# A change to a kernel

A Trainium2 kernel in Tile. Each change is traced through the code before it is run; then its result is given, and at the end why.

## The inputs

From the reference program:

~~~python
D_MODEL = 1024
BATCH = 1
SEQ = 128
DEPTH = 2
DEC_BATCH = 1
DEC_SEQ = 512
PAST_LEN = 128
GRID_W = 64
D_MIX = D_MODEL
A_HEADS = 4
A_QK = 64
A_V = 2 * A_QK
A_WIDTH = A_HEADS * A_V
B_HEADS = 4
B_DK = 64
B_DV = 64
B_WIDTH = B_HEADS * B_DV
B_QKV = B_HEADS * (2 * B_DK + B_DV)
C_HEADS = 4
C_DK = 64
C_DV = 64
C_KEYS = C_HEADS * C_DK
C_WIDTH = C_HEADS * C_DV
SHORT_CONV = 3
DELTA_CHUNK = 64
HGRN_CHUNK = 16
Q_BLOCK = 128
ROPE_BASE = 10000.0
D_FF = ((8 * D_MODEL // 3 + 255) // 256) * 256
ALPHA = (2 * DEPTH) ** 0.25
BETA_INIT = (8 * DEPTH) ** -0.25
LN_EPS = 1e-5
RMS_EPS = 1e-6
IN_SPLITS = (A_HEADS * 2 * A_QK, A_HEADS * 2 * A_QK, A_WIDTH,
             B_QKV, B_WIDTH, 2 * B_HEADS, 2 * B_HEADS,
             C_KEYS, 2 * C_KEYS, C_WIDTH, C_WIDTH)
D_IN = sum(IN_SPLITS)
kernel_name = 'hybrid_diff_delta_hgrn2_dit_step'
~~~

The reference program's inputs, by name, type and shape:

~~~text
x_prompt: float32 [1, 128, 1024]
x_sample: float32 [1, 512, 1024]
cache_attn_k: float32 [1, 2, 128, 4, 128]
cache_attn_v: float32 [1, 2, 128, 4, 128]
state_delta: float32 [1, 2, 2, 4, 64, 64]
state_hgrn: float32 [1, 2, 2, 4, 64, 64]
c: float32 [1, 1024]
c_ctx: float32 [1024]
w_mod: float32 [2, 1024, 6144]
b_mod: float32 [2, 6144]
w_in: float32 [2, 1024, 3856]
conv_w: float32 [2, 3, 768]
delta_a_log: float32 [2, 2, 4]
delta_dt_bias: float32 [2, 2, 4]
delta_norm: float32 [2, 64]
hgrn_lb: float32 [2, 2, 256]
hgrn_norm: float32 [2, 64]
diff_lambda: float32 [2, 4, 64]
diff_norm: float32 [2, 128]
w_out: float32 [2, 1024, 1024]
ln_g: float32 [2, 2, 1024]
ln_b: float32 [2, 2, 1024]
w_ffn_in: float32 [2, 1024, 5632]
w_ffn_out: float32 [2, 2816, 1024]
~~~

## The kernel

This version passes the check below. Parts that the changes do not touch are left out, as marked.

~~~python
import math
from contextlib import ExitStack
import numpy as np
import concourse.bass as bass
import concourse.tile as tile
from concourse import mybir
from concourse._compat import with_exitstack
F32 = mybir.dt.float32
F32R = mybir.dt.float32r
U8 = mybir.dt.uint8
AF = mybir.ActivationFunctionType
ALU = mybir.AluOpType
AX = mybir.AxisListType
PSUM = bass.MemoryType.PSUM
DRAM = bass.MemoryType.DRAM
P = 128
D = 1024
DEPTH = 2
NLAT = 512
NPRO = 128
NTOK = NLAT + NPRO
NT = NTOK // P
# ... lines 23 to 27 left out
HT = NTOK // 2
AH = 4
ALPHA = (2 * DEPTH) ** 0.25
LN_EPS = 1e-5
RMS_EPS = 1e-6
GRID_W = 64
C_AQ, C_AK, C_AV, C_BQKV, C_BG, C_CQ, C_CF, C_CI = 0, 512, 1024, 1536, 2304, 2576, 2832, 3344
NB = 272
# ... lines 36 to 42 stand in the diff
_CONST = {}
def _const_arrays():
    if _CONST:
        return _CONST["f"], _CONST["m"], _CONST["o"]
    r = np.arange(P)[:, None]
    t = np.arange(P)[None, :]
    same = (r // 64) == (t // 64)
    rc = r % 64
    tc = np.arange(64)[None, :]
    parts = {
        "ident": r == t,
        "sel": np.concatenate([r % 32 == 0, r % 32 == 1], 1),
        "bo": np.concatenate([r < 64, r >= 64], 1),
        "identc": rc == tc,
# ... lines 57 to 62 left out
        "mstr": np.concatenate([rc > tc, rc < tc], 1),
        "blk": (rc // 16) == (tc // 16),
        "tri": np.concatenate([((rc // 16) == (tc // 16)) & (rc > tc), ((rc // 16) == (tc // 16)) & (rc < tc)], 1),
        "eye": (r % 16) == np.arange(16)[None, :],
        "minc": np.concatenate([rc <= tc, rc >= tc], 1),
    }
    lv = []
    for b in (16, 32):
        blk = (rc // (2 * b)) == (tc // (2 * b))
        up_r, up_t = (rc // b) % 2, (tc // b) % 2
        lv += [blk & (up_r == 1) & (up_t == 0), blk & (up_r == 0) & (up_t == 1)]
    parts["lvl"] = np.concatenate(lv, 1)
    half, nf = 32, 16
# ... lines 76 to 78 left out
    pos = np.where((d < half)[:, None], (tok // GRID_W)[None, :], (tok % GRID_W)[None, :]).astype(np.float32)
    ang = pos * inv_freq[d % nf][:, None]
    sgn = np.where((d % half) < nf, -1.0, 1.0).astype(np.float32)[:, None]
    parts["cos"] = np.cos(ang)
    parts["sin"] = np.sin(ang) * sgn
    offs, cols, n = {}, [], 0
    for k, a in parts.items():
        a = np.ascontiguousarray(np.broadcast_to(a, (P, a.shape[1])).astype(np.float32))
# ... lines 87 to 93 stand in the diff
    return _CONST["f"], _CONST["m"], _CONST["o"]
@with_exitstack
def tile_trunk(
    ctx: ExitStack,
    tc: tile.TileContext,
    x_prompt, x_sample, cache_attn_k, cache_attn_v, state_delta, state_hgrn, c, c_ctx,
    w_mod, b_mod, w_in, conv_w, delta_a_log, delta_dt_bias, delta_norm, hgrn_lb, hgrn_norm,
    diff_lambda, diff_norm, w_out, ln_g, ln_b, w_ffn_in, w_ffn_out, constf, constm,
    y_prompt, y_sample, new_attn_k, new_attn_v, new_state_delta, new_state_hgrn,
):
# ... lines 104 to 106 left out
    cp = ctx.enter_context(tc.tile_pool(name="cp", bufs=1, side="left"))
    praw = ctx.enter_context(tc.tile_pool(name="praw", bufs=3, side="left"))
    phl = ctx.enter_context(tc.tile_pool(name="phl", bufs=4, side="left"))
    HL = {"seq": [(phl, "hl", 4)], "i": 0}
    dr = ctx.enter_context(tc.tile_pool(name="dr", bufs=1, space=DRAM))
    PS = {}
    psp = ctx.enter_context(tc.tile_pool(name="ps", bufs=1, space=PSUM))
# ... lines 114 to 120 left out
        PSQ["tiles"] = PSQ["pool"].__enter__()
# ... lines 122 to 127 left out
    def ps_next(cls, shape, name):
# ... lines 129 to 131 left out
        pair = t in ("Q", "R")
# ... lines 133 to 135 left out
        ps = (psp if t[0] == "P" else PSQ["tiles"]).tile(shape, F32, tag=f"ps_{t}", name=name)
# ... lines 137 to 139 left out
    def psS(cls, name):
        ps = ps_next(cls, [P, 512], name)
        return ps[:, 0, :] if len(ps.shape) == 3 else ps
    psum_banks(True)
    psum_phase(t=PP2 + RR, m=PP1, x=QQ)
    V, A, G, S = nc.vector, nc.scalar, nc.gpsimd, nc.sync
    def mm(out, lhsT, rhs, start=True, stop=True, **kw):
        nc.tensor.matmul(out, lhsT, rhs, start=start, stop=stop, **kw)
    def tt(eng, out, a, b, op):
        return eng.tensor_tensor(out, a, b, op)
    def bc(ap, axis, n):
        a = ap.unsqueeze(axis)
        sh = list(a.shape)
        sh[axis] = n
        return a.to_broadcast(sh)
    loaded = {}
    def load_consts(pool, first, last):
        names = list(offs)
        names = names[names.index(first):names.index(last) + 1]
        a, b = offs[first][0], offs[last][1]
        t = pool.tile([P, b - a], F32, tag=f"c_{first}", name=f"c_{first}")
# ... lines 161 to 163 left out
    def K(name):
        return loaded[name]
# ... lines 166 to 176 left out
    xT = xTp.tile([P, 2, KT, NTOK], F32R, name="xT0")
# ... lines 178 to 181 left out
    load_consts(cp, "ident", "identc")
    ident = K("ident")
    cm = cp.tile([P, KT, 32], F32, name="cm")
    G.memset(cm, 0.0)
    psc = psS("x", "ps_c")
    nc.tensor.transpose(psc[:, :2 * KT], crow, ident[:2 * KT, :2 * KT])
# ... lines 188 to 190 left out
    prow = cp.tile([NR, P], F32, tag="prow", name="prow")
# ... lines 192 to 196 left out
    pcol = cp.tile([P, NR], F32, name="pcol")
# ... lines 198 to 200 left out
    AFFINE = ((V, V), (G, G))
    SHARED = [(3, 3), 3]
    def raw_unit(src, kt, n):
        raw = praw.tile([P, 1024], F32, tag="raw", name="raw")
        rv = raw[:, :kt * n].rearrange("p (k n) -> p k n", k=kt)
        S.dma_start(rv, src)
# ... lines 207 to 213 left out
    def unit(src, kt, n):
        raw, _ = raw_unit(src, kt, n)
        seq = [x_ for x_ in HL["seq"] for _ in range(x_[2])]
        hp_, tag, n_ = seq[HL["i"] % len(seq)]
        hl = hp_.tile([P, 2, 1024], F32R, tag=tag, bufs=n_, name="hl")
        HL["i"] += 1
        with behind():
            A.copy(hl[:, 0, :kt * n], raw[:, :kt * n])
            tt(V, hl[:, 1, :kt * n], raw[:, :kt * n], hl[:, 0, :kt * n].bitcast(F32), ALU.subtract)
        return hl[:, :, :kt * n].rearrange("p x (k n) -> p x k n", k=kt)
    PASSES = ((0, 0), (0, 1), (1, 0))
    def gemm_Ts(us, xT, name):
        out = [[] for _ in us]
        for h in range(2):
            for j, u in enumerate(us):
                ps = psS("g", f"{name}_{j}_{h}")
                for k in range(KT):
                    for i, (wi, xi) in enumerate(PASSES):
                        mm(ps[:, :320], u[:, wi, k, :], xT[:, xi, k, h * 320:(h + 1) * 320],
# ... lines 233 to 237 left out
    def gemm_N(ps, n, aT, tau, units, first=True, last=True):
        tot = sum(len(ks) for _, ks in units)
        j = 0
        for u, ks in units:
            for i, k in enumerate(ks):
                for q, (wi, xi) in enumerate(PASSES):
                    mm(ps[:, :n], (aT(xi, k) if callable(aT) else aT[:, xi, k])[:, tau * P:(tau + 1) * P], u[:, wi, i, :],
# ... lines 245 to 250 left out
    def bg_units(l):
        return [(rowunit(w_in[l], k0, nk, C_BG, NB), list(range(k0, k0 + nk))) for k0, nk in ((0, 3), (3, 3), (6, 2))]
    xr = ip.tile([P, KT, NTOK], F32, name="xr")
# ... lines 254 to 260 left out
    def load_x(tau):
        xt = ip.tile([P, D], F32, tag="xt", bufs=5, name=f"xt{tau}")
        S.dma_start(xt, xin(0, tau))
        for ka in (0, 4):
            pv = psS("t", f"pti{tau}_{ka}").rearrange("p (b t) -> p b t", t=P)
            for k in range(4):
                nc.tensor.transpose(pv[:, k, :], xt[:, (ka + k) * P:(ka + k + 1) * P], ident)
            o = xr[:, ka:ka + 4, tau * P:(tau + 1) * P]
            if ka:
                V.tensor_copy(o, pv)
            else:
                A.copy(o, pv)
    def piece():
        g, i, pc = pieces.pop(0)
        ps = psS("m", f"psm0_{i}_{g}")
        for k in range(KT):
            mm(ps[32 * (k % 4):32 * (k % 4) + 32, :256], cm[:, k, :], pc[:, k, :], start=(k < 4), stop=(k >= 4))
        ms = ip.tile([P, 256], F32, tag="msi", bufs=2, name=f"msi{g}_{i}")
        V.tensor_copy(ms, ps[:, :256])
        pq = psS("x", f"pmc{g}_{i}")
        for hf in range(2):
            mm(pq[:, 2 * hf:2 * hf + 2], ms[:, hf * P:(hf + 1) * P], K("sel"))
        ks = slice(2 * g, 2 * g + 2)
        V.scalar_tensor_tensor(mcol[:, i, ks], pq[:, :4].rearrange("p (h j) -> p h j", j=2), float(i),
                               bc(bcol[:, i, ks], 2, 2), ALU.add, ALU.add)
        if i == 0:
            for k in range(2 * g, 2 * g + 2):
                for j, cs in enumerate((slice(0, NLAT), slice(NLAT, NTOK))):
# ... lines 289 to 294 left out
    ps0 = psS("x", "ps_par")
    nc.tensor.transpose(ps0[:, :NR], prow, ident[:NR, :NR])
# ... lines 297 to 303 left out
    load_x(4)
    bgu = None
    for g in range(1, 4):
        load_piece(g, 1)
        piece()
        load_piece(g, 0)
# ... lines 310 to 319 stand in the diff
    lbs = cp.tile([P, 2, 2], F32, name="lbs")
    tt(V, lbm, lbx[:, :, 0, :], lbx[:, :, 1, :], ALU.max)
    for l in range(DEPTH):
        tt(V, lbe[:, :, l, :], lbx[:, :, l, :], lbm, ALU.subtract)
    A.activation(lbe, lbe, AF.Exp)
    tt(V, lbs, lbe[:, :, 0, :], lbe[:, :, 1, :], ALU.add)
# ... lines 326 to 328 left out
    lbv = cp.tile([P, DEPTH, 2, 2], F32, name="lbv")
    lbi = cp.tile([P, DEPTH, 2, 2], F32, name="lbi")
# ... lines 331 to 335 left out
    onesj = cp.tile([P, 2, 32], F32, tag="prow", name="onesj")
# ... lines 337 to 339 left out
    nhalf = cp.tile([P, 8], F32, name="nhalf")
    G.memset(nhalf, -0.5)
    prm = []
    for l in range(DEPTH):
        d = {}
        lam_init = 0.8 - 0.6 * math.exp(-0.3 * l)
        dl = cp.tile([P, 2, 2, 64], F32, tag="dl", name=f"dl{l}")
        S.dma_start(dl.rearrange("p a b d -> p (a b d)"),
                    diff_lambda[l].rearrange("f d -> (f d)").partition_broadcast(P))
        pr = cp.tile([P, 2, 64], F32, tag="dlp", name=f"dlp{l}")
        tt(V, pr, dl[:, :, 0, :], dl[:, :, 1, :], ALU.mult)
        sm = cp.tile([P, 2], F32, tag="dls", name=f"dls{l}")
        V.tensor_reduce(sm, pr, axis=AX.X, op=ALU.add)
        A.activation(sm, sm, AF.Exp)
        d["nlam"] = cp.tile([P, 1], F32, name=f"nlam{l}")
        tt(V, d["nlam"], sm[:, 1:2], sm[:, 0:1], ALU.subtract)
        V.tensor_scalar_add(d["nlam"], d["nlam"], -lam_init)
        d["dn"] = cp.tile([P, P], F32, name=f"dn{l}")
        S.dma_start(d["dn"], diff_norm[l].partition_broadcast(P))
        V.tensor_scalar_mul(d["dn"], d["dn"], 1.0 - lam_init)
        for nm, src in (("bn", delta_norm), ("cn", hgrn_norm)):
            d[nm] = cp.tile([P, 64], F32, name=f"{nm}{l}")
            S.dma_start(d[nm], src[l].partition_broadcast(P))
        ga = cp.tile([P, 2, 2, 4], F32, tag="ga", name=f"ga{l}")
# ... lines 364 to 367 left out
        d["ea"] = cp.tile([P, 2, 2, 2], F32, name=f"ea{l}")
        d["dt"] = cp.tile([P, 2, 2, 2], F32, name=f"dt{l}")
        for nm, i in (("ea", 0), ("dt", 1)):
            V.tensor_copy(d[nm], ga[:, i].rearrange("p d (a e) -> p e d a", e=2))
# ... lines 372 to 375 left out
    xs2 = [dr.tile([NTOK, D], F32, name=f"xf_{l}") for l in range(DEPTH - 1)]
    osc = [dr.tile([NTOK, 256], F32, name=f"osc{l}") for l in range(DEPTH)]
    gsc = [dr.tile([NTOK, 512], F32, name=f"gsc{l}") for l in range(DEPTH)]
    vsc = [dr.tile([NTOK, 512], F32, name=f"vsc{l}") for l in range(DEPTH)]
    cqs = [dr.tile([256, NTOK], F32, name=f"cqs{l}") for l in range(DEPTH)]
    cfs = [dr.tile([512, NTOK], F32, name=f"cfs{l}") for l in range(DEPTH)]
    cis = [dr.tile([NTOK, 256], F32, name=f"cis{l}") for l in range(DEPTH)]
    qksc = [dr.tile([2, AH, P, NTOK], F32, name=f"qksc{l}") for l in range(DEPTH)]
    qkhi = [dr.tile([2, AH, P, NLAT], F32, name=f"qkhi{l}") for l in range(DEPTH)]
    bm = cp.tile([P, 256], F32, name="mbias")
    G.memset(bm, 0.0)
    QR = [slice(j, j + 97, 32) for j in range(2)]
    def modulation(l, vecs):
        for i in vecs:
# ... lines 390 to 392 left out
            ps = psS("m", f"psm{l}_{i}")
            for k in range(KT):
                raw, _ = raw_unit(w_mod[l][k * P:(k + 1) * P, i * D:(i + 1) * D].unsqueeze(1), 1, D)
                for g in range(4):
                    mm(ps[32 * g:32 * g + 32, :256], cm[:, k, :], raw[:, g * 256:(g + 1) * 256],
# ... lines 398 to 400 left out
            ms = cp.tile([P, 256], F32, tag="ms", name=f"ms{l}_{i}")
# ... lines 402 to 405 left out
    def rowload(pool, src, tag, t=None):
        if t is None:
            t = pool.tile([P, D], F32, tag=tag, bufs=1, name=tag)
        S.dma_start(t, src.partition_broadcast(P))
# ... lines 410 to 412 left out
    def to_T(src, xT, tau, name, groups=((0, 4), (4, 8)), k0=0, cls="t"):
        for ka, kb in groups:
            nk = kb - ka
            pv = psS(cls, f"{name}_{ka}")[:, :nk * P].rearrange("p (b t) -> p b t", t=P)
            for k in range(nk):
                nc.tensor.transpose(pv[:, k, :], src[:, (ka + k - k0) * P:(ka + k + 1 - k0) * P], ident)
            hi = xT[:, 0, ka:kb, tau * P:(tau + 1) * P]
            last = [A.copy(hi, pv),
                    tt(V, xT[:, 1, ka:kb, tau * P:(tau + 1) * P], pv, hi.bitcast(F32), ALU.subtract)]
        return last
    def affine(l, si, mi, ln, pool, tag, bufs):
# ... lines 424 to 426 left out
        for j in range(2):
            for k, src in enumerate((rows[0][j], rows[1][j], ln_g[ln], ln_b[ln])):
                S.dma_start(v[16 * j:16 * j + 16, k], src if k < 2 else src.rearrange("(q n) -> q n", n=64))
# ... lines 430 to 436 left out
    def affine_rows(pool, l, si, mi, pre=None):
        return [[rowload(pool, modvec(l, i, j), f"{nm}{j}", pre and pre[2 * j + k])
                 for k, (i, nm) in enumerate(((si, "sc"), (mi, "sh")))] for j in range(2)]
    def ln_next(pool, r, st, mv, rs, rows, xT, tau, name, into=None):
# ... lines 441 to 444 left out
        if tau < (SHARED[0][CUR[0]] if name[0] == "a" else SHARED[1]):
# ... lines 446 to 448 left out
            for hf in range(2):
                cs = slice(hf * 512, hf * 512 + 512)
# ... lines 451 to 458 left out
    def ln_rest(r, mv, rs, g, b, dst):
        eng = AFFINE
        V.scalar_tensor_tensor(rs[:, :, 1], mv[:, :, 0], -1.0, rs[:, :, 0], ALU.mult, ALU.mult)
        for tau in range(NT):
            A.activation(r[tau], r[tau], AF.Identity, scale=rs[:, tau, 0:1], bias=rs[:, tau, 1:2])
            em, ea = eng[tau % len(eng)]
# ... lines 465 to 467 left out
    def ln_last(r, st, mv, rs, g, b, tau, dst):
# ... lines 469 to 472 left out
        if n < D:
            V.scalar_tensor_tensor(rs[:, tau, 1:2], mv[:, tau, 0:1], -1.0, rs[:, tau, 0:1], ALU.mult, ALU.mult)
            A.activation(r[:, n:], r[:, n:], AF.Identity, scale=rs[:, tau, 0:1], bias=rs[:, tau, 1:2])
            tt(G, r[:, n:], r[:, n:], g[:, n:], ALU.mult)
            tt(G, r[:, n:], r[:, n:], b[:, n:], ALU.add)
            S.dma_start(dst[:, n:], r[:, n:])
# ... lines 479 to 557 stand in the diff
        kn = key_T(taus[0])
        for i, tau in enumerate(taus):
            x, nxt = X[tau], key_T(taus[i + 1]) if i + 1 < len(taus) else None
            ps = psS("h", f"pha{l}_{tau}")
            pa = ps[:, :256].rearrange("p (h v) -> p h v", v=64)
            for h in range(4):
# ... lines 564 to 570 stand in the diff
        sq = pool.tile([P, 4, 64], F32, tag="hn_sq", bufs=2 if gcol else 1, name=f"sq{name}")
        tt(G, sq, o, o, ALU.mult)
        ss = pool.tile([P, 4], F32, tag="hn_ss", bufs=2, name=f"ss{name}")
        V.tensor_reduce(ss, sq, axis=AX.X, op=ALU.add)
        V.tensor_scalar(ss, ss, 1.0 / 64, RMS_EPS, ALU.mult, ALU.add)
        tt(G, ss, ss, nhalf[:, 0:4], ALU.pow)
        gt = pool.tile([P, 4, 64], F32, tag="hn_g", bufs=2 if gcol else 1, name=f"g{name}")
        S.dma_start(gt.rearrange("p h d -> p (h d)"), gsc[l][tau * P:(tau + 1) * P, gcol:gcol + 256])
# ... lines 579 to 585 stand in the diff
            S.dma_start(Sst[0 if d == 0 else LT - 1][64 * d:64 * d + 64],
                        state_hgrn[0, l, d].rearrange("h k v -> k h v"))
        def out(tau):
            Q, _, _, aT, v = st[tau]
            ps = psS("h", f"pho{l}_{tau}")
# ... lines 591 to 597 stand in the diff
            ready.append((head_norm_out(l, tau, o, 256, hp, f"h{l}_{tau}"), tau))
            turn(HKEEP[l])
        def turn(keep):
# ... lines 601 to 607 stand in the diff
        yield
        for i in range(LT - 1):
            for d in range(2):
                a = i if d == 0 else LT - 1 - i
                b = a + 1 if d == 0 else a - 1
                ds_ = slice(64 * d, 64 * d + 64)
                tt(V, Sst[b][ds_], Sst[a][ds_], bc(st[a][1][ds_], 2, 64), ALU.mult)
                tt(V, Sst[b][ds_], Sst[b][ds_], st[a][2][ds_], ALU.add)
        for tau in range(LT):
            out(tau)
            yield
        turn(0)
    def delta_prep_g(l, bb, dp):
        R = {}
# ... lines 622 to 628 left out
        tt(V, g, bb[:, :, 1, :], bc(prm[l]["dt"].rearrange("p e d a -> p (e d a)"), 1, NT), ALU.add)
# ... lines 630 to 632 left out
        A.activation(t1, t1, AF.Ln, bias=1.0)
        V.tensor_scalar_max(g, g, 0.0)
        tt(V, g, g, t1, ALU.add)
        tt(V, g, g, bc(prm[l]["ea"].rearrange("p e d a -> p (e d a)"), 1, NT), ALU.mult)
        R["g"] = g
        ps = psS("d1", f"pdc{l}")
        pc = ps[:, :4 * NT * 8].rearrange("p (k t j) -> p k t j", k=4, t=NT)
        g5 = g.rearrange("p t (e d a) -> p t e d a", e=2, d=2)
        for k, mats in enumerate((("le", "ge"), ("gt", "lt"))):
            for d in range(2):
                for e in range(2):
                    mm(pc[:, k].rearrange("p t (e d a) -> p t e d a", e=2, d=2)[:, :, e, d, :],
                       K(mats[d]), g5[:, :, e, d, :])
        for k in range(2):
            mm(pc[:, 2 + k], K(f"ch{k}"), g)
# ... lines 648 to 655 left out
    def delta_prep_n(l, cv, R, dp):
        ps = psS("d1", f"pds{l}")
        for tau in range(NT):
            tsl = slice(tau * P, (tau + 1) * P)
            sq = dp.tile([P, 4, P], F32, tag="t2k", bufs=6, name=f"dsq{l}_{tau}")
            A.activation(sq, cv[:, 0:4, tsl], AF.Square)
            for j in range(4):
                mm(ps[:, tau * 8 + 2 * j:tau * 8 + 2 * j + 2], sq[:, j, :], K("bo"))
# ... lines 664 to 671 left out
        A.activation(rn, rt, AF.Exp, scale=-0.5)
# ... lines 673 to 694 left out
    def delta_local(l, taus, cv, R, dp, st, done):
        T = {tau: {} for tau in taus}
        nu = 8 * len(taus)
        def t2k(name, tau):
            return dp.tile([P, 2, 2, 2, 64], F32, tag="t2k", bufs=6, name=f"{name}{l}_{tau}")
        def per_chunk(out, lhs, rhs):
            for j in range(8):
                for c_ in range(2):
                    cs = slice(64 * c_, 64 * c_ + 64)
                    mm(out[cs, j, :], lhs(j)[cs], rhs(j)[cs])
# ... lines 705 to 708 left out
        V.tensor_copy(WA, bc(K("eye"), 1, nu))
        def local(tau, Lc):
            x = T[tau]
            n_ = f"{l}_{tau}"
            gt_ = R["g"][:, tau].rearrange("p (e d a) -> p e d a", e=2, d=2)
            expo = []
            for nm, msk, mats in (("E", "mstr", ("le", "ge")), ("F", "minc", ("gt", "lt"))):
                gm = t2k("gm" + nm, tau)
                mk = K(msk).rearrange("p (d s) -> p d s", d=2)
                for e in range(2):
                    tt(G, gm[:, e], bc(mk, 2, 2), bc(gt_[:, e], 3, 64), ALU.mult)
                ps = psS("d1", f"pd{nm}{n_}")
                pv = ps.rearrange("p (e d x) -> p e d x", e=2, d=2)
                for d in range(2):
                    mm(pv[:, :, d, :], K(mats[d]), gm[:, :, d].rearrange("p e a s -> p e (a s)"))
                y = t2k("x" + nm, tau)
# ... lines 725 to 727 left out
            ps = psB("d2", f"pdkq{n_}")
            pv = ps[:, :, :256].rearrange("p e (a x s) -> p e a x s", a=2, x=2)
            for c_ in range(2):
                csl = slice(tau * P + 64 * c_, tau * P + 64 * c_ + 64)
                for a in range(2):
                    for e in range(2):
                        es = slice(64 * e, 64 * e + 64)
                        mm(pv[64 * c_:64 * c_ + 64, e, a], cv[es, 2 + a, csl], cv[es, a:a + 3:2, csl])
            tt(G, flat(E), flat(E), bc(R["sM"][:, tau], 2, 64), ALU.mult)
            M = st["u"][:, tau]
            mi = K("minc").rearrange("p (d s) -> p d s", d=2)
            AT = st["AT"]
            for e in range(2):
                tt(V, M[:, e], bc(pv[:, e, :, 1, :], 1, 2), E[:, e], ALU.mult)
                tt(G, ET[:, e], ET[:, e], bc(mi, 2, 2), ALU.mult)
                tt(V, AT[:, tau, e], bc(pv[:, e, :, 0, :], 1, 2), ET[:, e], ALU.mult)
            x["M"] = M
            i = taus.index(tau)
            L, Tm = scratch(tau), dp.tile([P, 2, 2, 64], F32, tag="dTm", bufs=1, name=f"dTm{l}_{tau}")
            for dst, d in ((Tm, 1), (L[:, :, 0], 0)):
                tri = K("tri")[:, 64 * d:64 * d + 64].unsqueeze(1).unsqueeze(1).to_broadcast([P, 2, 2, 64])
# ... lines 749 to 751 left out
            V.tensor_reduce(Lc[:, 8 * i:8 * i + 8], flat(L).rearrange("p j (b s) -> p j s b", s=16),
                            axis=AX.X, op=ALU.add)
        lv = K("lvl").rearrange("p (b d s) -> p b d s", b=2, d=2)
        for tau in taus:
# ... lines 756 to 758 left out
        for i in range(1, 15):
# ... lines 760 to 763 left out
            tt(V, rv, rv, bc(LcA[:, :, i], 2, i + 1), ALU.mult)
            tt(V, wv, wv, rv, ALU.subtract)
        for k in range(0, len(taus), 2):
            yield from delta_solve(l, taus[k:k + 2], taus, T, WA, cv, R, dp, st, t2k, per_chunk, scratch, lv)
            done.update(taus[k:k + 2])
    def delta_solve(l, taus, order, T, W, cv, R, dp, st, t2k, per_chunk, scratch, lv):
        for tau in taus:
            x = T[tau]
            i = order.index(tau)
            mb, M = t2k("mb", tau), x["M"]
            for e in range(2):
                tt(G, mb[:, e], M[:, e], bc(lv[:, 0], 2, 2), ALU.mult)
                tt(G, M[:, e], M[:, e], bc(lv[:, 1], 2, 2), ALU.mult)
            x["mb"] = [mb, M]
            W6, WT = scratch(tau), t2k("WT", tau)
            tt(V, flat(W6).rearrange("p j (b s) -> p j b s", s=16), bc(W[:, 8 * i:8 * i + 8], 2, 4),
               bc(K("blk").rearrange("p (b s) -> p b s", s=16), 1, 8), ALU.mult)
            V.transpose(flat1(WT), flat1(W6))
            x["X"], x["Z"] = (WT, W6), (W6, WT)
# ... lines 783 to 785 left out
        for b in range(2):
            for tau in taus:
                x = T[tau]
                ps = psS("d1", f"pdy{b}{l}_{tau}")
                pv = ps.rearrange("p (j s) -> p j s", s=64)
# ... lines 791 to 808 left out
        for tau in taus:
            x = T[tau]
            n_ = f"{l}_{tau}"
            X = of(x["X"])
# ... lines 813 to 816 left out
            kn = st["kn"]
# ... lines 818 to 820 left out
            kb, vb = t2k("kb", tau), t2k("vb", tau)
# ... lines 822 to 826 left out
            pv = ps.rearrange("p (j s) -> p j s", s=64)
# ... lines 828 to 840 left out
        ps = psB("dc", f"pdc{name}")
# ... lines 842 to 855 left out
        for d, (tau, c_, cs) in enumerate(where):
            eb = R["ebl"][cs, tau].rearrange("p (e d a) -> p e d a", e=2, d=2)[:, :, d, :]
            tt(G, kd[cs], st["kn"][cs, tau], bc(eb, 3, 64), ALU.mult)
        for d, (tau, c_, cs) in enumerate(where):
# ... lines 860 to 864 left out
        for d, (tau, c_, cs) in enumerate(where):
# ... lines 866 to 873 left out
    def delta_out(l, tau, cv, R, st, Sn, dp):
        n_ = f"{l}_{tau}"
        psv = psS("d1", f"pdav{n_}")
        pv = psv[:, :256].rearrange("p (e a s) -> p e a s", e=2, a=2)
# ... lines 878 to 885 left out
        ps = psB("d2", f"pdqs{n_}")
        pq = ps[:, :, :256].rearrange("p e (d a v) -> p e d a v", d=2, a=2)
        for c_ in range(2):
# ... lines 889 to 953 left out
        A.activation(junk, o, AF.Square, accum_out=sm[:, 0:1])
# ... lines 955 to 965 left out
    def softmax_pair(l, views, nk, ap_, name):
        nm = ap_.tile([P, 2], F32, tag="anm", bufs=4, name=f"anm{name}")
# ... lines 968 to 983 left out
    def attn_load_qk(l, h, cls):
# ... lines 985 to 1006 left out
        ps = psS(cls, f"pack{l}_{h}")
# ... lines 1008 to 1013 left out
        for m in range(2):
            for i in range(2):
                src = ps[hv[i], (i ^ m) * P:((i ^ m) + 1) * P]
# ... lines 1017 to 1020 left out
    def attn_load(l, h, ap_):
        n_ = f"{l}_{h}"
        qd, kd, kl, qp, kp = early_qk.pop((l, h), None) or attn_load_qk(l, h, "pt")
        vf = ap_.tile([P, NT + 1, P], F32, tag="avf", bufs=2, name=f"avf{n_}")
        hs = slice(h * P, (h + 1) * P)
# ... lines 1026 to 1028 left out
    def attention(l, h, ap_, got):
        n_ = f"{l}_{h}"
        qd, kd, kl, qp, kp, vf = got.pop(h)
        for qt in range(LT):
# ... lines 1033 to 1044 left out
            po = psS("po", f"pao{nn}")
# ... lines 1046 to 1059 left out
        ps = psB("as", f"pas{nn}")
# ... lines 1061 to 1064 left out
        ps = psS("pt", f"pat{nn}")
# ... lines 1066 to 1068 left out
        po = psS("po", f"pao{nn}")
# ... lines 1070 to 1073 left out
    def evac(z, ps, func, scale=1.0):
# ... lines 1075 to 1082 left out
    def proj_B(l, i, xT, cv, wp):
        ps = gemm_T(colunit(w_in[l], C_BQKV + i * P), xT, f"pbq{l}_{i}")
# ... lines 1085 to 1087 left out
        A.copy(cb[:, 1:321], ps[0])
        A.copy(cb[:, 321:513], ps[1][:, :192])
        A.copy(cb[:, 515:643], ps[1][:, 192:])
# ... lines 1091 to 1098 left out
    def proj_bg(l, us, xT, bb, wp):
        for tau in range(NT):
            ps = psS("n", f"pbg{l}_{tau}")
# ... lines 1102 to 1106 left out
    def proj_C(l, xT, wp):
        W = w_in[l]
        for i in range(4):
            ps = gemm_T(colunit(W, C_CF + i * P), xT, f"pcf{l}_{i}")
            d_, a_ = i // 2, i % 2
            z = wp.tile([P, NTOK], F32, tag="cb", bufs=2, name=f"cf{l}_{i}")
# ... lines 1113 to 1117 left out
        for tau in range(NT):
            ps = psS("n", f"pci{l}_{tau}")
            gemm_N(ps, 512, xT, tau, us)
            z = wp.tile([P, 256], F32, tag="ca", bufs=2, name=f"ci{l}_{tau}")
            A.copy(z, ps[:, :256])
# ... lines 1123 to 1126 left out
        for i in range(2):
            ps = gemm_T(colunit(W, C_CQ + i * P), xT, f"pcq{l}_{i}")
            z = wp.tile([P, NTOK], F32, tag="cb", bufs=2, name=f"cq{l}_{i}")
            evac(z, ps, AF.Silu)
            S.dma_start(cqs[l][i * P:(i + 1) * P, :], z)
            yield
    def proj_A(l, xT, wp):
        W = w_in[l]
        cosT, sinT = K("cos"), K("sin")
        swap = list(range(16, 32)) + list(range(16))
        for h in range(AH):
            for qk, c0, sc in ((0, C_AQ, 0.125), (1, C_AK, 1.0)):
                ps = gemm_T(colunit(W, c0 + h * P), xT, f"paq{l}_{h}_{qk}")
                z = wp.tile([P, NTOK], F32, tag="cb", bufs=2, name=f"az{l}_{h}_{qk}")
# ... lines 1141 to 1147 left out
                A.copy(zh, z[:, :NLAT])
# ... lines 1149 to 1153 left out
        for tau in range(NT):
            ps = psS("n", f"pav{l}_{tau}")
            gemm_N(ps, 512, xT, tau, us)
            avt = wp.tile([P, 512], F32, tag="ca", bufs=2, name=f"avt{l}_{tau}")
            A.copy(avt, ps)
# ... lines 1159 to 1162 left out
    def run(*gens):
        gens = list(gens)
        while gens:
            for g in list(gens):
# ... lines 1167 to 1173 left out
    for l in range(DEPTH):
# ... lines 1175 to 1178 left out
        cv = dp.tile([P, 6, NTOK], F32, name=f"cv{l}")
        bb = cp.tile([P, NT, 2, 8], F32, tag="bb", name=f"bb{l}")
        st_ = {
# ... lines 1182 to 1184 left out
            "kn": dp.tile([P, NT, 2, 2, 64], F32, name=f"dkn{l}"),
# ... lines 1186 to 1190 left out
        R = delta_prep_g(l, bb, dp)
# ... lines 1192 to 1201 left out
        def proj_rest():
# ... lines 1203 to 1205 left out
            yield from proj_A(l, xT, dp)
            yield from proj_C(l, xT, dp)
        def attn():
            got = {0: attn_load(l, 0, tp)}
            for h in range(AH):
                yield from attention(l, h, tp, got)
            flush(l, 0)
        def mods():
            yield from modulation(l, (3, 4, 2))
            yield
            affine(l, 4, 3, (l, 0), praw, "raw", 3)
            yield
            if l + 1 < DEPTH:
                yield from modulation(l + 1, (1,))
        def mods_late():
            yield from modulation(l, (5,))
            if l + 1 < DEPTH:
                yield from modulation(l + 1, (0,))
        held = {}
        def after_proj(rest):
            nonlocal tp
            close(xTc)
            held["T"], tp = pool(f"T{l}", sA)
            XT[0] = None
            held["f5"] = tp.tile([P, 4, NTOK], F32, name=f"hf{l}")
            for d in range(2):
                S.dma_start(held["f5"][64 * d:64 * d + 64],
                            cfs[l][d * 256:(d + 1) * 256, :].rearrange("(h j) t -> j h t", j=64))
            psum_phase(d1=["P2"], m=["P2b"], d2_dc_as=["Q", "R"], pt_po=PP1)
            return [(attn(), TURNS[l][5]), (wait(), 1, open_h)]
        def wait():
            for _ in range(TURNS[l][6]):
# ... lines 1238 to 1243 left out
        def delta_T():
            on = xT[:, 1, 2:4, :].bitcast(F32).rearrange("p k t -> p (k t)").rearrange("p (t c) -> p t c", c=256)
            S.dma_start(on, osc[l].rearrange("(t p) c -> p t c", p=P))
            yield
            for tau in range(NT):
                to_T(on[:, tau], xT, tau, f"ptd{l}_{tau}", ((4, 6),), 4, "h")
                yield
        def open_h(rest):
            nonlocal xT, xTc
            close(ec)
            close(dc)
# ... lines 1255 to 1268 stand in the diff
        loc, chn = delta(l, cv, R, st_, db, da)
        run((loc, TURNS[l][0], after_delta), (chn, TURNS[l][1], after_delta), (proj_rest(), TURNS[l][2], after_proj))
        close(held["T"])
        close(held["H"])
        psum_banks(True)
        psum_phase(n=QQ + RR + PP1[:1], m=PP1[1:], t=PP2)
        rc, rp = pool(f"R{l}", "right")
        r = [rp.tile([P, D], F32, name=f"r{l}_{tau}") for tau in range(NT)]
        st = [rp.tile([P, 2, 6], F32, name=f"st{l}_{tau}") for tau in range(NT)]
# ... lines 1278 to 1281 left out
        hx, hxp = pool(f"hx{l}", "left")
# ... lines 1283 to 1289 left out
        pre = [lp.tile([P, D], F32, tag=t_, name=f"{t_}{l}") for t_ in ("sc0", "sh0", "sc1", "sh1")]
        gm = [lp.tile([P, D], F32, name=f"gm{l}_{j}") for j in range(2)]
        def residual(ps, gate, x, rt, nh, stt):
            cs = slice(nh * 512, (nh + 1) * 512)
# ... lines 1294 to 1297 left out
        def ffn_T(src, tau, name):
            n0 = max(0, min(P, HT - tau * P))
            a, b = tau * P + n0 - HT, tau * P + P - HT
            for ka in (0, 4):
                pv = psS("t", f"{name}_{ka}").rearrange("p (b t) -> p b t", t=P)
                for k in range(4):
                    nc.tensor.transpose(pv[:, k, :], src[:, (ka + k) * P:(ka + k + 1) * P], ident)
                if n0 < P and ka == 0:
                    last = [A.copy(fA[:, :, a:b], pv[:, :, n0:])]
                n = P if ka else n0
                if n:
                    hi = xT[:, 0, ka:ka + 4, tau * P:tau * P + n]
                    last = [A.copy(hi, pv[:, :, :n]),
                            tt(V, xT[:, 1, ka:ka + 4, tau * P:tau * P + n], pv[:, :, :n], hi.bitcast(F32), ALU.subtract)]
                if n0 < P and ka:
                    last[1] = tt(V, fS[:, :, a:b], fA[:, :, a:b], pv[:, :, n0:], ALU.add)
            return last
        def ffn_sums(a, b):
# ... lines 1316 to 1318 left out
            def two(src, hi, lo):
                A.copy(hi, src)
                tt(V, lo, src, hi.bitcast(F32), ALU.subtract)
# ... lines 1322 to 1334 left out
        for tau in range(1, NT):
# ... lines 1336 to 1340 left out
        pss = [psS("n", f"pop{l}_0_{tau}") for tau in range(NT)]
        us0 = [(rowunit(w_out[l], 2 * i, 2, 0, 512), [2 * i, 2 * i + 1]) for i in (2, 3, 0, 1)]
        for tau in range(NT):
            gemm_N(pss[tau], 512, xT, tau, us0[:2], last=False)
        for tau in range(NT):
# ... lines 1346 to 1350 left out
        def in_two(raw, n, tile_):
            with behind():
                A.copy(tile_[:, 0, :n], raw)
# ... lines 1354 to 1365 left out
        for tau in range(NT):
            for _ in range(2):
                next(late_m, 0)
            ps = psS("n", f"pop{l}_1_{tau}")
# ... lines 1370 to 1379 left out
        ha = fp.tile([P, 2, 4, NTOK], F32R, name=f"ha{l}")
# ... lines 1381 to 1386 left out
        def prod(ps, w, k0, x, start=True):
            for k in range(4):
                for i, (wi, xi) in enumerate(PASSES):
                    mm(ps[:, :HT], w[:, wi, (k0 + k) * P:(k0 + k + 1) * P], XQ[x](xi, k),
                       start=(start and k == 0 and i == 0), stop=(k == 3 and i == 2), skip_group_check=not start)
        part_a = {}
        def pair_a(f):
# ... lines 1394 to 1396 left out
            a_ = psS("g", f"pfa{l}_{f}")
# ... lines 1398 to 1400 left out
            else:
                s1 = fp.tile([P, HT], F32, tag="s1", bufs=2, name=f"s1_{l}_{f}")
                sg = fp.tile([P, NTOK], F32, tag="sg", bufs=2, name=f"sg{l}_{f}")
            A.copy(s1, a_[:, :HT])
# ... lines 1405 to 1407 left out
        def pair_b(f, kh):
# ... lines 1409 to 1422 left out
            c_ = psS("g", f"pfc{l}_{f}")
            prod(c_, w_t12, 0, "s1")
            b_ = psS("g", f"pfb{l}_{f}")
# ... lines 1426 to 1428 left out
            up = fp.tile([P, HT], F32, tag="up", bufs=1, name=f"up_{l}_{f}")
            tt(V, u2, b_[:, :HT], s1, ALU.add)
            tt(V, u4, c_[:, :HT], u2, ALU.add)
            d_ = psS("g", f"pfd{l}_{f}")
            prod(d_, w_u, 0, "s3")
            tt(V, u4, d_[:, :HT], u4, ALU.add)
            prod(c_, w_u, 4, "s4", start=False)
            tt(V, up, c_[:, :HT], u2, ALU.add)
            def out(hf, other):
                cs = slice(hf * HT, hf * HT + HT)
                tt(V, sg[:, cs], sg[:, cs], other, ALU.mult)
                A.copy(h_(0, kh)[:, cs], sg[:, cs])
                return tt(V, h_(1, kh)[:, cs], sg[:, cs], h_(0, kh)[:, cs].bitcast(F32), ALU.subtract)
            out(0, up)
# ... lines 1443 to 1545 left out
~~~

## The check

Each version is built for the chip and then run in the instruction-level simulator with its race detector on. The run must end, and the outputs must be finite and agree with the reference within bounds. A version can fail by a data race, a semaphore race, a deadlock, NaN or inf, wrong values, a read of memory that it has not written, or a refusal by the build. The simulator fills memory that was never written with NaN and refuses most reads of bytes that still belong to an earlier tile. Tile gives a tile its slot at its first write; tiles of one tag take their slots in the order in which the code first writes them, while other ready work may be reordered; a deadlock over slots is found when the kernel is built.

## Change 1, to the kernel above

~~~diff
--- before.py
+++ after.py
@@ -36,7 +36,6 @@
 AHEAD = 4
 FF_PARTS = ((0, 4), (4, 8), (8, 12), (12, 16), (16, 18), (18, 22))
 TURNS = ((2, 2, 1, 2, 1, 1, 4), (2, 2, 1, 2, 1, 1, 4))
-NQ2 = (3, 2)
 LATE = (2, 2)
 HKEEP = (1, 0)
 PRE = (1, 1)
@@ -87,7 +86,10 @@
         offs[k] = (n, n + a.shape[1])
         n += a.shape[1]
         cols.append(a)
-    m = [((rc // (2 * b)) == (tc // (2 * b))) & ((rc // b) != (tc // b)) for b in (1, 2, 4, 8, 16, 32)]
+    m = []
+    for b in (1, 2, 4, 8, 16, 32):
+        blk = (rc // (2 * b)) == (tc // (2 * b))
+        m += [blk & (rc // b < tc // b), blk & (rc // b > tc // b)]
     _CONST["f"] = np.concatenate(cols, 1)
     _CONST["m"] = np.concatenate(m, 1).astype(np.float32)
     _CONST["o"] = offs
@@ -310,10 +312,12 @@
         piece()
     piece()
     close(ic)
-    hmask = cp.tile([P, 6 * 64], U8, name="hmask")
-    hmf = cp.tile([P, 6 * 64], F32, tag="dl", name="hmf")
-    S.dma_start(hmf, constm)
-    V.tensor_copy(hmask, hmf)
+    hmask = cp.tile([P, 12 * 64], U8, name="hmask")
+    for i in range(3):
+        cs_ = slice(256 * i, 256 * i + 256)
+        hmf = cp.tile([P, 256], F32, tag="dl", name=f"hmf{i}")
+        S.dma_start(hmf, constm[:, cs_])
+        V.tensor_copy(hmask[:, cs_], hmf)
     lbx = pcol[:, 36:44].rearrange("p (d l b) -> p d l b", d=2, l=DEPTH)
     lbm = cp.tile([P, 2, 2], F32, name="lbm")
     lbe = cp.tile([P, 2, DEPTH, 2], F32, name="lbe")
@@ -479,79 +483,85 @@
         V.scalar_tensor_tensor(r[:, :n], r[:, :n], mv[:, tau, 0:1], g[:, :n], ALU.subtract, ALU.mult)
         V.scalar_tensor_tensor(r[:, :n], r[:, :n], rs[:, tau, 0:1], b[:, :n], ALU.mult, ALU.add)
         S.dma_start(dst[:, :n], r[:, :n])
-    def hgrn_local(l, taus, hp, st, hqm, f5):
+    def hgrn_local(l, taus, hp, st, f5):
         X = {}
-        q5 = hp.tile([P, 4, NTOK], F32, name=f"hq{l}")
+        x5 = hp.tile([P, 4, NTOK], F32, name=f"hx{l}")
+        y5 = hp.tile([P, 4, NTOK], F32, name=f"hy{l}")
         v5 = hp.tile([P, NT, 256], F32, name=f"hv{l}")
-        for d in range(2):
-            ds_ = slice(64 * d, 64 * d + 64)
-            S.dma_start(q5[ds_], cqs[l].rearrange("(h j) t -> j h t", j=64))
+        LO, HI = slice(0, 64), slice(64, 128)
+        for sl, t5 in ((LO, x5), (HI, x5), (HI, y5)):
+            S.dma_start(t5[sl], cqs[l].rearrange("(h j) t -> j h t", j=64))
         S.dma_start(v5, cis[l].rearrange("(t p) c -> p t c", p=P))
         for tau in taus:
             tsl = slice(tau * P, (tau + 1) * P)
             n_ = f"{l}_{tau}"
-            q, f, v = q5[:, :, tsl], f5[:, :, tsl], v5[:, tau]
-            Kr = hp.tile([P, 4, P], F32, tag="hK", bufs=NT, name=f"hK{n_}")
+            x, y, f, v = x5[:, :, tsl], y5[:, :, tsl], f5[:, :, tsl], v5[:, tau]
             T = hp.tile([P, 4, P], F32, tag="hT", bufs=NT, name=f"hT{n_}")
             aD = hp.tile([P, 4, 64], F32, tag="haD", bufs=NT, name=f"haD{n_}")
-            X[tau] = dict(q=q, f=f, v=v, Q=q, K=Kr, T=T, aD=aD, Tv=f, To=0)
-        def diag(x, rhs, nm):
-            ps = psS("h", nm)
+            X[tau] = dict(x=x, y=y, f=f, v=v, kq=((y[LO], x[LO]), (x[HI], y[HI])), T=T, aD=aD, Tv=f, To=0)
+        def chunks():
+            for h in range(4):
+                for d in range(2):
+                    for c_ in range(2):
+                        yield h, d, c_, slice(64 * c_, 64 * c_ + 64)
+        for tau in taus:
+            x = X[tau]
+            f, (kf, qf), (kb, qb) = x["f"], *x["kq"]
+            kt = hp.tile([P, 4, P], F32, tag="hk0", bufs=2, name=f"hk0{l}_{tau}")
+            V.tensor_scalar(kt, f, -1.0, 1.0, ALU.mult, ALU.add)
+            ps = psS("h", f"ph0_{l}_{tau}")
             pv = ps[:, :256].rearrange("p (h t) -> p h t", t=64)
             for h in range(4):
                 for c_ in range(2):
                     cs = slice(64 * c_, 64 * c_ + 64)
-                    mm(pv[cs, h, :], x["K"][:, h, cs], rhs[:, h, cs])
-            return pv
-        for tau in taus:
-            x = X[tau]
-            V.tensor_scalar(x["K"], x["f"], -1.0, 1.0, ALU.mult, ALU.add)
-            tt(V, x["aD"], diag(x, x["q"], f"ph0_{l}_{tau}"), bc(K("identc"), 1, 4), ALU.mult)
-            tt(G, x["Q"], x["q"], x["f"], ALU.mult)
+                    mm(pv[cs, h, :], kt[:, h, cs], x["x"][:, h, cs])
+            for k, sl in ((kf, LO), (kb, HI)):
+                A.copy(k, kt[sl])
+            tt(V, x["aD"], pv, bc(K("identc"), 1, 4), ALU.mult)
+            for q, sl in ((qf, LO), (qb, HI)):
+                tt(G, q, q, f[sl], ALU.mult)
         yield
         for i, n in enumerate((1, 2, 4, 8, 16, 32, 64)):
             nb = P // (2 * n)
             for tau in taus:
                 x = X[tau]
-                Q, Kr, T, Tv = x["Q"], x["K"], x["T"], x["Tv"]
-                def half(ap, d, u):
-                    return ap[64 * d:64 * d + 64].rearrange("p h (b u n) -> p h b u n", u=2, n=n)[:, :, :, u, :]
+                T, Tv = x["T"], x["Tv"]
                 if n < 64:
-                    Qm = hqm[i][tau % len(hqm[i])]
+                    pv = [psS("h", f"ph{n}_{d}_{l}_{tau}")[:, :256].rearrange("p (h t) -> p h t", t=64) for d in range(2)]
+                    for h, d, c_, cs in chunks():
+                        k, q = x["kq"][d]
+                        mm(pv[d][cs, h, :], k[:, h, cs], q[:, h, cs])
                     for d in range(2):
-                        A.copy(half(Qm, d, 1 - d), half(Q, d, 1 - d))
-                    V.copy_predicated(x["aD"], bc(hmask[:, i * 64:(i + 1) * 64], 1, 4),
-                                      diag(x, Qm, f"ph{n}_{l}_{tau}"))
+                        V.copy_predicated(x["aD"], bc(hmask[:, (2 * i + d) * 64:(2 * i + d + 1) * 64], 1, 4), pv[d])
                 else:
                     aT = x["f"]
                     x["aT"] = aT
-                    ps = psS("h", f"ph{n}_{l}_{tau}")
-                    po = ps[:, :256].rearrange("p (h t) -> p h t", t=64)
+                    po = psS("h", f"ph{n}_{l}_{tau}")[:, :256].rearrange("p (h t) -> p h t", t=64)
                     for h in range(4):
                         for c_ in range(2):
                             cs, co = slice(64 * c_, 64 * c_ + 64), slice(64 - 64 * c_, 128 - 64 * c_)
-                            mm(po[cs, h, :], Kr[cs, h, cs], Q[cs, h, co])
+                            k, q = x["kq"][c_]
+                            mm(po[cs, h, :], k[:, h, cs], q[:, h, co])
                     for c_ in range(2):
                         cs, co = slice(64 * c_, 64 * c_ + 64), slice(64 - 64 * c_, 128 - 64 * c_)
                         A.copy(aT[cs, :, cs], x["aD"][cs])
                         A.copy(aT[cs, :, co], po[cs])
-                for d in range(2):
-                    up, lo = 1 - d, d
-                    def tb(u):
-                        y = Tv[64 * d:64 * d + 64].rearrange("p h (b u) -> p h b u", u=2)[:, :, :, u]
-                        return y.unsqueeze(3).to_broadcast([64, 4, nb, n])
-                    tt(V, half(Q, d, up), half(Q, d, up), tb(lo), ALU.mult)
-                    tt(G, half(Kr, d, lo), half(Kr, d, lo), tb(up), ALU.mult)
+                Tp = Tv.rearrange("p h (b u) -> p h b u", u=2)
+                def scaled(eng, ap, u):
+                    y = ap.rearrange("p h (b u n) -> p h b u n", u=2, n=n)[:, :, :, u, :]
+                    tt(eng, y, y, Tp[:, :, :, 1 - u].unsqueeze(3).to_broadcast([P, 4, nb, n]), ALU.mult)
+                scaled(G if tau % 2 else V, x["x"], 1)
+                scaled(G, x["y"], 0)
                 Tn = T[:, :, x["To"]:x["To"] + nb]
-                Tp = Tv.rearrange("p h (b u) -> p h b u", u=2)
                 tt(G, Tn, Tp[:, :, :, 0], Tp[:, :, :, 1], ALU.mult)
                 x["Tv"], x["To"] = Tn, x["To"] + nb
             yield
         def key_T(tau):
             ps = psS("h", f"phk{l}_{tau}")
             pk = ps.rearrange("p (j t) -> p j t", t=P)
-            for h in range(4):
-                nc.tensor.transpose(pk[:, h, :], X[tau]["K"][:, h, :], ident)
+            for d, sl in enumerate((LO, HI)):
+                for h in range(4):
+                    nc.tensor.transpose(pk[:, h, sl], X[tau]["kq"][d][0][:, h, :], ident[sl, sl])
             kn = hp.tile([P, 4, P], F32, tag="hkn", bufs=2, name=f"hkn{l}_{tau}")
             A.copy(kn, pk)
             return kn
@@ -564,7 +574,7 @@
                 mm(pa[:, h, :], kn[:, h, :], x["v"][:, h * 64:h * 64 + 64])
             Ab = x["T"][:, :, 0:64]
             A.copy(Ab, pa)
-            st[tau] = (x["Q"], x["Tv"][:, :, 0], Ab, x["aT"], x["v"])
+            st[tau] = ([q for _, q in x["kq"]], x["Tv"][:, :, 0], Ab, x["aT"], x["v"])
             kn = nxt
         yield
     def head_norm_out(l, tau, o, gcol, pool, name):
@@ -579,7 +589,7 @@
         tt(V, o, o, bc(ss, 2, 64), ALU.mult)
         tt(G, o, o, gt, ALU.mult)
         return o.rearrange("p h d -> p (h d)")
-    def hgrn(l, hp, hqm, xT, f5):
+    def hgrn(l, hp, xT, f5):
         ready = []
         st, Sst = {}, [hp.tile([P, 4, 64], F32, name=f"hS{l}_{t}") for t in range(LT)]
         for d in range(2):
@@ -591,7 +601,8 @@
             for h in range(4):
                 hs = slice(h * 64, h * 64 + 64)
                 if tau < LT:
-                    mm(ps[:, hs], Q[:, h, :], Sst[tau][:, h, :], start=True, stop=False)
+                    for d in range(2):
+                        mm(ps[:, hs], Q[d][:, h, :], Sst[tau][64 * d:64 * d + 64, h, :], start=(d == 0), stop=False)
                 mm(ps[:, hs], aT[:, h, :], v[:, hs], start=(tau == LT), stop=True)
             o = hp.tile([P, 4, 64], F32, tag="ho", bufs=3, name=f"ho{l}_{tau}")
             A.copy(o.rearrange("p h d -> p (h d)"), ps[:, :256])
@@ -601,7 +612,7 @@
             while len(ready) > keep:
                 o, tau = ready.pop(0)
                 to_T(o, xT, tau, f"pth{l}_{tau}", ((6, 8),), 6, "h")
-        yield from hgrn_local(l, list(range(NT)), hp, st, hqm, f5)
+        yield from hgrn_local(l, list(range(NT)), hp, st, f5)
         for d in range(2):
             S.dma_start(new_state_hgrn[0, l, d].rearrange("h k v -> k h v"), st[LT][2][64 * d:64 * d + 64])
         out(LT)
@@ -1255,14 +1266,9 @@
             xTc, xTp = pool(f"xT_{l + 1}", sB)
             xT = XT[0] = xTp.tile([P, 2, KT, NTOK], F32R, name=f"xT{l + 1}")
             held["H"], hp = pool(f"H{l}", sB)
-            hqm = [[hp.tile([P, 4, P], F32, name=f"hqm{l}_{i}_{j}") for j in range(2 if i < NQ2[l] else 1)]
-                   for i in range(6)]
-            for t_ in hqm:
-                for q_ in t_:
-                    G.memset(q_, 0.0)
             psum_banks(True)
             psum_phase(**{"as": ["Q"], "m": ["R1"], "h": PP2 + ["R2"], "pt_po": PP1})
-            return [(mods(), TURNS[l][3]), (hgrn(l, hp, hqm, xT, held["f5"]), TURNS[l][4]), (delta_T(), 1)]
+            return [(mods(), TURNS[l][3]), (hgrn(l, hp, xT, held["f5"]), TURNS[l][4]), (delta_T(), 1)]
         tp, over = None, []
         psum_banks(False)
         psum_phase(g_n=PP1, d1=PP2, d2=["Q"], dc=["R"])
~~~

### Trace

1. The hunks in order.
- `NQ2` is removed.
- `constm` grows from 6 to 12 masks of 64 columns, an upper and a lower one per level.
- `hmask` becomes [128, 768] U8, filled in three pieces through `hmf` [128, 256] F32, tag "dl".
- `hgrn_local`: `q5`, `hK` and `hqm` give way to `x5`, `y5` and `kt` (tag "hk0"). Keys and queries are 64-partition views in `kq`. Levels n<64 use two "h" PSUM tiles. `scaled` replaces the `half` products.
- `key_T`: eight 64-partition transposes into one PSUM tile.
- `st[tau]` holds two query views.
- `out`: the state matmul splits into two of K=64 into `ps[:, hs]`.
- `open_h`: the `hqm` tiles and their GpSimd memsets go.

2. `hmask`. Trips i=0,1,2 cover columns 0:256, 256:512, 512:768, which is 12×64. `hmf` is 1024 bytes per partition and `dl` [P,2,2,64] F32 is also 1024, so the tag does not grow. With one slot, each `hmf` is released by its `V.tensor_copy` before the next DMA writes. The last read, i=5, d=1, is columns 704:768, inside the tile.

3. Who writes `x5` and `y5` before the first read? DMAs fill `x5[LO]`, `x5[HI]`, `y5[HI]` with q. `y5[LO]` gets no DMA. `kq` is ((y[LO], x[LO]), (x[HI], y[HI])), so kf=y[LO], qf=x[LO], kb=x[HI], qb=y[HI]. `A.copy(k, kt[sl])` writes y[LO] for each tau in the first loop, ahead of the level loop that reads it. All five token tiles are covered. The same copy overwrites x[HI] with the backward key; the diagonal matmuls that read `x["x"]` as q stand earlier in the code, and Tile orders that write after the read. No unwritten byte is read.

4. Diagonal. `mm(pv[cs, h, :], kt[:, h, cs], x["x"][:, h, cs])` contracts 128 partitions, with q on both halves of x, as `diag` did. Output partitions 0:64 and 64:128, single matmuls, one row tile. Then qf and qb are multiplied by `f[sl]`, inputs starting on the same partition (0 with 0, 64 with 64). Values equal the old `Q`.

5. `scaled`. Old code, d=0: Q half 1 times T[0], K half 0 times T[1]. d=1: Q half 0 times T[1], K half 1 times T[0]. New: `scaled(.., x, 1)` multiplies half 1 by `Tp[..., 0]` on all partitions, which is qf on LO and kb on HI. `scaled(G, y, 0)` multiplies half 0 by `Tp[..., 1]`, which is kf on LO and qb on HI. All four products match. At n=64, nb=1, `Tv` is the n=32 product at offset 64+32+16+8+4=124, width 2, in `T`, so the overwrite of `f` by `aT` does not touch it. Two SBUF inputs on V both start at partition 0.

6. Masks. Rows are key positions, columns query positions. Mask 2i is `rc // b < tc // b`, key before query, paired with `pv[0]`, the forward direction. Mask 2i+1 pairs with `pv[1]`. The old zeroed `Qm` kept forward queries only in the upper half and backward queries only in the lower half, which selects the same entries.

7. Level matmuls and banks. For d=0 both operands start at partition 0, for d=1 at partition 64, K=64 each: two different row tiles. The Trainium skill, PSUM — Partial Sum Buffer, states that different row tiles may not access one bank at once, and that two TensorE writes from different row tiles of one tiling mode into one bank and quadrant raise the collision error. Here `pv[0]` and `pv[1]` are separate `psS` tiles, live together, so on separate banks. Class "h" has `PP2 + ["R2"]`; the tag rotation in `ps_next` is left out. Within `pv[d]` every write comes from one row tile. This place is kept apart by the second tile.

8. n=64. `mm(po[cs, h, :], k[:, h, cs], q[:, h, co])` with `kq[c_]`: c_=0 reads rows 0:64 and writes partitions 0:64, c_=1 reads rows 64:128 and writes partitions 64:128. Two row tiles share a bank but write quadrants 0-1 and 2-3 respectively, so bank and quadrant never coincide.

9. `key_T`. `pk` is one `psS` tile, [128, 4, 128] F32, 2 KiB, one bank. Each transpose takes a [64, 128] input with `ident[sl, sl]` starting on the same partition, and writes [128, 64] on all 128 partitions.
- d=0, h=0..3: input partitions 0:64, columns h·128+0:64.
- d=1, h=0..3: input partitions 64:128, columns h·128+64:128.
The d=0, h=3 transpose (row tile 0) is directly followed by d=1, h=0 (row tile 64). Both write quadrants 0-3 of the same bank. Is anything between them? The columns are disjoint, so no data dependency exists, and the same page says disjoint addresses in one bank and quadrant still collide. The Trainium skill, TensorE: Matmul & The Clock Gate, states that matmuls start and end in program order, yet those in distinct row groups run concurrently, starting about 4 ns apart. Order therefore does not separate them. Tile gives two TensorE instructions queue order only, which does not suffice across row tiles. The old code had one 128-row transpose per head. This pair is an unordered bank conflict, first at `key_T(taus[0])` of layer 0.

10. `out`. For tau<LT, h=0: d=0 multiplies x[LO] by `Sst[0:64]` with start, d=1 multiplies y[HI] by `Sst[64:128]` without start, both into `ps[:, 0:64]` on 128 partitions, back to back. Partition bases of the operands agree, and the sum is right if executed serially: start on d=0, accumulate on d=1, then `aT`. Each head's group closes before the next start. But these are again row tiles 0 and 64 on one bank, now on the same 64 columns, with nothing between them on the TensorE queue. It recurs 4 heads × 4 tiles per layer. `out(LT)` skips the pair.

11. Removed block and space. The `hqm` memsets were waited on only by the `A.copy` into `Qm` and the `diag` matmuls, all removed. Pool H loses `hK` (5×2 KiB) and 9 or 8 `hqm` tiles of 2 KiB, and gains one 10 KiB tile and 4 KiB of `kt`, a net fall. `cp` gains 384 bytes of `hmask` and loses 512 on "dl".

12. Weighing. Values, written-before-read and space close in steps 2 to 6 and 11. No operand shown breaks a partition rule for the build. The conflicts of steps 9 and 10 stand in program order on every schedule: `key_T` comes first, `out` repeats it on overlapping bytes. The forecast is a PSUM bank conflict between row tiles, reported as a data race at the first `key_T`, or at `out` if transposes are treated differently.

Verdict before the run: it fails with a data race (chance of passing: 10 in 100).

### Result

The version failed with a data race.

~~~text
PsumBankConflict: PSUM bank conflict (core 0): PE WRITE(phk0_0_5884) and the earlier PE WRITE(phk0_0_5884) both use PSUM bank 0, partitions 0-31, and nothing orders them: the earlier instruction is PE instruction #3264 and engine PE is only synchronized with PE instructions through #3239. PSUM collision: two Tensor Engine matmuls from different row tiles (stationary operands at SBUF partitions 0 and 64, tiling mode 64x128) write the same PSUM bank quadrant (partitions 0-127 and 0-127) without ordering. The PE array runs different row tiles of one tiling mode concurrently; on trn2 this is NRT error 1004 (PSUM_COLLISION) at 4 or more fp32 columns per matmul and silently wrong sums at 1-2 columns.
Prior Instruction I-5888 :  PE Matmult out=[dt.float32@phk0_0_5884_set+384:[[512, 128], [1, 64]]] in=[dt.float32@c_ident_82_set:[[196, 64], [1, 64]], dt.float32@hy0_4278_set+1920:[[2560, 64], [1, 128]]] start_tensor_calc=True stop_tensor_calc=True is_transpose=True tile_size=(64, 128) tile_position=(0, 0) 
Current Instruction I-5889 :  PE Matmult out=[dt.float32@phk0_0_5884_set+64:[[512, 128], [1, 64]]] in=[dt.float32@c_ident_82_set+12608:[[196, 64], [1, 64]], dt.float32@hx0_4277_set+163840:[[2560, 64], [1, 128]]] start_tensor_calc=True stop_tensor_calc=True is_transpose=True tile_size=(64, 128) tile_position=(64, 0) 
~~~

## Trying a fix

Step 9 found this fault: I-5888 and I-5889 are the d=0, h=3 and d=1, h=0 transposes of `key_T` into `phk0_0`, row tiles 0 and 64 in bank 0. Each direction needs its own bank. Step 10's same slip in `out` is mended by one 128-row query operand.

~~~diff
--- before.py
+++ after.py
@@ -558,11 +558,10 @@
             yield
         def key_T(tau):
-            ps = psS("h", f"phk{l}_{tau}")
-            pk = ps.rearrange("p (j t) -> p j t", t=P)
+            kn = hp.tile([P, 4, P], F32, tag="hkn", bufs=2, name=f"hkn{l}_{tau}")
             for d, sl in enumerate((LO, HI)):
+                pk = psS("h", f"phk{d}_{l}_{tau}")[:, :256].rearrange("p (h t) -> p h t", t=64)
                 for h in range(4):
-                    nc.tensor.transpose(pk[:, h, sl], X[tau]["kq"][d][0][:, h, :], ident[sl, sl])
-            kn = hp.tile([P, 4, P], F32, tag="hkn", bufs=2, name=f"hkn{l}_{tau}")
-            A.copy(kn, pk)
+                    nc.tensor.transpose(pk[:, h, :], X[tau]["kq"][d][0][:, h, :], ident[sl, sl])
+                A.copy(kn[:, :, sl], pk)
             return kn
         kn = key_T(taus[0])
@@ -575,5 +574,6 @@
             Ab = x["T"][:, :, 0:64]
             A.copy(Ab, pa)
-            st[tau] = ([q for _, q in x["kq"]], x["Tv"][:, :, 0], Ab, x["aT"], x["v"])
+            A.copy(x["y"][LO], x["x"][LO])
+            st[tau] = (x["y"], x["Tv"][:, :, 0], Ab, x["aT"], x["v"])
             kn = nxt
         yield
@@ -602,6 +602,5 @@
                 hs = slice(h * 64, h * 64 + 64)
                 if tau < LT:
-                    for d in range(2):
-                        mm(ps[:, hs], Q[d][:, h, :], Sst[tau][64 * d:64 * d + 64, h, :], start=(d == 0), stop=False)
+                    mm(ps[:, hs], Q[:, h, :], Sst[tau][:, h, :], start=True, stop=False)
                 mm(ps[:, hs], aT[:, h, :], v[:, hs], start=(tau == LT), stop=True)
             o = hp.tile([P, 4, 64], F32, tag="ho", bufs=3, name=f"ho{l}_{tau}")
~~~

Each `key_T` tile now receives one row tile. After its key is transposed, `y[LO]` is free; copying `qf` there joins it to `qb` in `y[HI]`, so `out` contracts 128 rows in one matmul with the same sum. Two "h" tiles per key add only slot rotation, as the levels already use, and no SBUF space is added. The remaining risk is a schedule or another conflict in code after the first failure. Chance of passing: 88 in 100.

The patched version passed the check.

The patched version passes, so the reported conflict is gone from the simulated run; it was not run on a chip. The patch cures the fault: each `key_T` tile receives one row tile, and `out` has one full-height operand. A bank for each direction is one cure, not the only one: a wait between the two row tiles would also do. Which banks the two tiles get rests on the left-out lines of `ps_next`; on one slot, the second tile would wait for the `A.copy` that reads the first. It gives up the split state matmul and adds a copy into `y[LO]` per token tile, unused by `out(LT)`. No run tested the `out` hunk alone, so its need rests on the rule and not on a run.

## Why change 1 failed

The deciding rule is in the message and in the Trainium skill, PSUM — Partial Sum Buffer: two row tiles of one tiling mode must not write one bank and quadrant unsynchronised, and disjoint columns do not help. A chip would likely raise error 1004 (not run). Before the change, one 128-row transpose per head in `key_T` and one 128-row state matmul per head in `out` kept these lines to a single row tile.

The trace in hindsight. Step 9 decided it. The result settles the doubt of step 12: transposes fall under the row-tile rule. Step 7 stands although the tag rotation in `ps_next` is left out, since two live tiles never share a bank; the patched version keeps those level matmuls and passed. Step 8 likewise stands, kept apart by quadrants. The "4 tiles" of step 10 rests on `LT`, whose definition is left out, and no run reached that conflict: the first stopped at `key_T`, and the patched version no longer has it.

To carry over. When a change splits a 128-row transpose or matmul into parts on different row tiles, such as halves whose operands start at partitions 0 and 64, check whether the parts write the same PSUM bank and quadrant with no wait between them. Disjoint columns and TensorE queue order do not separate two row tiles of one tiling mode there; another bank, another quadrant or a wait does.
